# A change to a kernel

A Trainium2 kernel in Tile for eight cores. Each change is traced through the code before it is run; then its result is given, and at the end why.

## The inputs

From the reference program:

~~~python
D_MODEL = 1024
BATCH = 1
SEQ = 512
DEPTH = 1
GDN_HEADS = 8
GDN_HEAD_DIM = 128
GDN_WIDTH = GDN_HEADS * GDN_HEAD_DIM
CONV_WIDTH = 4
GDN_CHUNK = 64
FOX_HEADS = 16
FOX_HEAD_DIM = 64
FOX_WIDTH = FOX_HEADS * FOX_HEAD_DIM
FOX_BLOCK = 128
D_FF = -(-8 * D_MODEL // (3 * 256)) * 256
EPS = 1e-6
IN_SPLITS = (
    GDN_WIDTH, GDN_WIDTH, GDN_WIDTH,
    GDN_WIDTH,
    GDN_HEADS, GDN_HEADS,
    FOX_WIDTH, FOX_WIDTH, FOX_WIDTH,
    FOX_HEADS,
    FOX_WIDTH,
    D_MODEL, D_MODEL,
)
D_IN = sum(IN_SPLITS)
kernel_name = "hybrid_gdn_fox_gated_merge"
_drawn_inputs = setup_float32
def setup_float32(seed: int = 0) -> dict:
    key = jax.random.key(0)
    ks = jax.random.split(key, 20)
    f32 = jnp.float32
    def dense(k, fan_in, fan_out):
        return jax.random.normal(k, (DEPTH, fan_in, fan_out), f32) * fan_in ** -0.5
    def gain(k, n):
        return 1.0 + 0.02 * jax.random.normal(k, (DEPTH, n), f32)
    x = jax.random.normal(ks[0], (BATCH, SEQ, D_MODEL), f32)
    dt = jnp.exp(jax.random.uniform(ks[5], (DEPTH, GDN_HEADS), f32,
                                    minval=np.log(1e-3), maxval=np.log(1e-1)))
    return {
        "x": x,
        "norm_mix_w": gain(ks[1], D_MODEL),
        "w_in": dense(ks[2], D_MODEL, D_IN),
        "conv_w": jax.random.normal(ks[3], (DEPTH, CONV_WIDTH, 3 * GDN_WIDTH), f32) * CONV_WIDTH ** -0.5,
        "a_log": jnp.log(jax.random.uniform(ks[4], (DEPTH, GDN_HEADS), f32, minval=1.0, maxval=16.0)),
        "dt_bias": dt + jnp.log(-jnp.expm1(-dt)),
        "gdn_norm_w": gain(ks[6], GDN_HEAD_DIM),
        "fox_f_bias": jax.random.uniform(ks[7], (DEPTH, FOX_HEADS), f32, minval=1.0, maxval=4.0),
        "w_branch_a": dense(ks[8], GDN_WIDTH, D_MODEL),
        "w_branch_b": dense(ks[9], FOX_WIDTH, D_MODEL),
        "w_out": dense(ks[10], D_MODEL, D_MODEL),
        "norm_ffn_w": gain(ks[11], D_MODEL),
        "w_gate": dense(ks[12], D_MODEL, D_FF),
        "w_up": dense(ks[13], D_MODEL, D_FF),
        "w_down": dense(ks[14], D_FF, D_MODEL),
        "norm_final_w": 1.0 + 0.02 * jax.random.normal(ks[15], (D_MODEL,), f32),
    }
def setup_float32(seed=0):
    import zlib
    import numpy as np
    out = dict(_drawn_inputs(seed))
    spreads = {}
    factors = {'norm_mix_w': 4.354, 'gdn_norm_w': 8.0, 'norm_ffn_w': 13.378, 'norm_final_w': 8.189}
    for name, (base, spread) in spreads.items():
        noise = np.random.default_rng([zlib.crc32(name.encode()), seed]).standard_normal(out[name].shape)
        drawn = base * np.exp(spread * noise) if base else spread * noise
        out[name] = __import__('jax').numpy.asarray(drawn.astype(out[name].dtype))
    for name, factor in factors.items():
        out[name] = (out[name] * factor).astype(out[name].dtype)
    return out
def setup_inputs():
    return {k: jnp.asarray(v).astype(jnp.bfloat16) for k, v in setup_float32(0).items()}
~~~

## The kernel

This version passes the check below.

~~~python
import numpy as np
import ml_dtypes
from concourse import mybir, bass
AF = mybir.ActivationFunctionType
OP = mybir.AluOpType
BF = mybir.dt.bfloat16
F32 = mybir.dt.float32
AX = ("core_a", "core_b", "hbm")
GRP = [list(range(8))]
def input_shard_spec():
    return {
        "w_gate": (None, None, AX),
        "w_up": (None, None, AX),
        "w_down": (None, AX, None),
        "a_log": (None, AX),
        "dt_bias": (None, AX),
        "fox_f_bias": (None, AX),
    }
def _consts():
    i = np.arange(128)
    ident = np.eye(128)
    triu = (i[:, None] <= i[None, :]).astype(np.float32)
    sl = (i[:, None] > i[None, :]).astype(np.float32)
    cm = np.where(i[None, :] > i[:, None], -1e30, 0.0)
    masks = []
    for b in (1, 2, 4, 8, 16, 32, 64):
        j, c = i[:, None], i[None, :]
        m = (j // (2 * b) == c // (2 * b)) & ((c // b) % 2 == 1) & ((j // b) % 2 == 0)
        masks.append(m.astype(np.float32))
    big = np.stack([triu, sl, cm] + masks, 1).reshape(128, -1)
    return ident.astype(ml_dtypes.bfloat16), big.astype(ml_dtypes.bfloat16)
def kernel(tc, ins, outs):
    nc = tc.nc
    x = ins["x"][0]
    out = outs[0][0]
    w = ins["w_in"][0]
    V, A, PE, G = nc.vector, nc.scalar, nc.tensor, nc.gpsimd
    c_id, c_big = _consts()
    t_id = nc.inline_tensor(c_id, name="c_id")
    t_big = nc.inline_tensor(c_big, name="c_big")
    pid = nc.sync.partition_id()
    def mm(o, l, r, start, stop, tr=False):
        return PE.matmul(o, l, r, start=start, stop=stop, skip_group_check=True, is_transpose=tr or None)
    def act(o, i, f, **k):
        return A.activation(o, i, f, **k)
    def table(name):
        A.preload_act_table_set(name)
    NLE, EXP = "natural_log_exp_and_others", "exp_and_others"
    ET = mybir.EngineType
    with tc.sbuf_pool(name="sb", bufs=1) as sb, tc.psum_pool(name="ps", bufs=1) as ps, \
            tc.manual_schedule(engines={ET.PE, ET.Activation, nc.vector.engine, nc.sync.engine}):
        def T(shape, dt, name, tag=None, bufs=None):
            tag = tag or SHARE.get(name)
            if tag is None:
                return sb.tile(shape, dt, name=name)
            return sb.tile(shape, dt, name=name, tag=tag, bufs=bufs or 1)
        SHARE = {}
        for tag, names in (
                ("xt0", "lnx0"), ("xt1", "rb0"), ("xt2", "rb1"),
                ("w_k", "dn00"), ("w_v", "dn01"), ("w_q", "dn10"), ("w_z", "dn11"),
                ("w_fq", "rd00"), ("w_fk", "rd01"), ("w_fv", "rd10"), ("w_fo", "rd11"),
                ("cb0", "junk1"), ("cb1", "junk3"), ("kq", "junk0"), ("uw", "junk2"),
                ("L3", "fw10"), ("L4", "fw11"), ("L5", "rso0"), ("L6", "rso1"), ("xt3", "gu00 gu02 gu11"), ("th_k", "thz"), ("th_v", "tho"), ("egb", "sq_q"),
                ("L0", "gu01"), ("L1", "gu10"), ("L2", "gu12"),
                ("PT", "fall"), ("xn0", "HT0"), ("xn1", "HT1")):
            for n in [tag] + names.split():
                SHARE[n] = tag
        _n = [0]
        def P(tag, shape, dt=F32):
            _n[0] += 1
            return ps.tile(shape, dt, name=f"{tag}{_n[0]}", tag=tag, bufs={"tu": 3, "y": 2, "x": 3}[tag])
        zero = T([128, 512], BF, "zero")
        V.memset(zero[:], 0.0)
        eps = T([128, 2], F32, "eps")
        V.memset(eps[:, 0:1], 1e-6)
        V.memset(eps[:, 1:2], 5.12e-10)
        ones = T([128, 128], BF, "ones")
        V.memset(ones[:], 1.0)
        ones1k = T([128, 128], BF, "ones1k")
        V.memset(ones1k[:], 1.0 / 1024)
        ones128 = T([128, 128], BF, "ones128")
        V.memset(ones128[:], 1.0 / 128)
        half4 = T([128, 4], F32, "half4")
        V.memset(half4[:], -0.5)
        sgn = T([128, 4, 4], F32, "sgn")
        V.memset(sgn[:], -1.0)
        V.memset(sgn[:, :, 0:1], 1.0)
        coef = T([128, 4], F32, "coef")
        V.memset(coef[:], -1.0)
        cwr = T([128, 128], BF, "cwr")
        nfr = T([128, 128], BF, "nfr")
        nrow = T([128, 128], BF, "nrow")
        bias4 = T([128, 4], BF, "bias4")
        V.memset(bias4[:], 0.0)
        warm = P("tu", [128, 512])
        def keep_warm(n):
            for _ in range(n):
                mm(warm[:], zero[:, 0:128], zero[:], True, True)
        table(NLE)
        xt = [T([128, 1024], BF, f"xt{i}") for i in range(4)]
        ident = T([128, 128], BF, "ident")
        big = T([128, 10, 128], BF, "big")
        alog = T([128, 1], BF, "alog")
        w4 = T([128, 8, 4], BF, "w4")
        apid = nc.scalar.partition_id()
        nc.scalar.dma_start(out=nrow[0:8, :], in_=ins["norm_mix_w"][0].rearrange("(k p) -> k p", p=128))
        for c in (1, 2, 0):
            nc.scalar.dma_start(out=cwr[4 * c:4 * c + 4, :], in_=ins["conv_w"][0][:, bass.ds(apid * 128 + 1024 * c, 128)])
        nc.gpsimd.dma_start(out=bias4[:, 0:1], in_=ins["dt_bias"][0:1, 0:1].partition_broadcast(128))
        nc.gpsimd.dma_start(out=bias4[:, 2:4], in_=ins["fox_f_bias"][0:1, 0:2].partition_broadcast(128))
        nc.gpsimd.dma_start(out=alog[:], in_=ins["a_log"][0:1, 0:1].partition_broadcast(128))
        nc.gpsimd.dma_start(out=nfr[0:8, :], in_=ins["norm_ffn_w"][0].rearrange("(k p) -> k p", p=128))
        nc.gpsimd.dma_start(out=nfr[8:16, :], in_=ins["norm_final_w"].rearrange("(k p) -> k p", p=128))
        nc.gpsimd.dma_start(out=nfr[16:17, :], in_=ins["gdn_norm_w"][0:1, :])
        for i in range(2):
            nc.sync.dma_start(out=xt[i][:], in_=x[i * 128:(i + 1) * 128, :])
        nc.sync.dma_start(out=ident[:], in_=t_id[:, :])
        for i in range(2, 4):
            nc.sync.dma_start(out=xt[i][:], in_=x[i * 128:(i + 1) * 128, :])
        ws = {}
        def load_w(name, off):
            t = T([128, 8, 128], BF, "w_" + name)
            nc.sync.dma_start(out=t[:], in_=w[:, bass.ds(pid * 128 + off, 128)].rearrange("(k p) c -> p k c", p=128))
            ws[name] = t
        load_w("k", 1024)
        nc.sync.dma_start(out=w4[:, :, 0:1], in_=w[:, bass.ds(pid + 4096, 1)].rearrange("(k p) c -> p k c", p=128))
        nc.sync.dma_start(out=w4[:, :, 1:2], in_=w[:, bass.ds(pid + 4104, 1)].rearrange("(k p) c -> p k c", p=128))
        nc.sync.dma_start(out=w4[:, :, 2:4], in_=w[:, bass.ds(pid * 2 + 7184, 2)].rearrange("(k p) c -> p k c", p=128))
        nc.sync.dma_start(out=big[:].rearrange("p a b -> p (a b)"), in_=t_big[:, :])
        load_w("fk", 5136)
        load_w("v", 2048)
        load_w("q", 0)
        load_w("fq", 4112)
        load_w("z", 3072)
        load_w("fv", 6160)
        load_w("fo", 7200)
        xm = T([128, 1024], BF, "xm")
        V.memset(xm[64:128, :], 0.0)
        wa = T([128, 8, 1024], BF, "wa")
        wb = T([128, 8, 1024], BF, "wb")
        wo = T([128, 8, 1024], BF, "wo")
        wg = T([128, 8, 384], BF, "wg")
        wu = T([128, 8, 384], BF, "wu")
        wd = T([128, 3, 1024], BF, "wd")
        V.memset(wg[:, :, 352:384], 0.0)
        V.memset(wu[:, :, 352:384], 0.0)
        V.memset(wd[96:128, 2, :], 0.0)
        TRIU, SL, CM = big[:, 0, :], big[:, 1, :], big[:, 2, :]
        MASK = [big[:, 3 + i, :] for i in range(7)]
        keep_warm(9)
        xn = [T([128, 2, 8, 128], BF, f"xn{i}") for i in range(2)]
        xnT = [xn[i // 2][:, i % 2, :, :] for i in range(4)]
        ssx = T([128, 4], F32, "ssx")
        lnx = T([128, 4], F32, "lnx")
        rsx = T([128, 4], F32, "rsx")
        cols = T([128, 40], F32, "cols")
        nmw, cwc, nfw, nlw, gnw = cols[:, 0:8], cols[:, 8:20], cols[:, 20:28], cols[:, 28:36], cols[:, 36:37]
        pcl = P("tu", [128, 40])
        mm(pcl[:, 0:8], nrow[0:8, :], ident[0:8, 0:8], True, True)
        V.tensor_copy(cols[:, 0:8], pcl[:, 0:8])
        def flat(t):
            return t[:].rearrange("p a b -> p (a b)")
        def bcol(c, k, n=128):
            return c.unsqueeze(2).to_broadcast([128, k, n])
        pkh = [P("y", [128, 2, 128]) for _ in range(2)]
        def k_tile(i):
            for k in range(8):
                mm(pkh[i // 2][:, i % 2, :], ws["k"][:, k, :], xnT[i][:, k, :], i % 2 == 0 and k == 0, k == 7)
        dgs = []
        def x_scale(i):
            junk = T([128, 1024], BF, f"junk{i}")
            act(junk[:], xt[i][:], AF.Square, accum_out=ssx[:, i:i + 1])
            act(lnx[:, i:i + 1], ssx[:, i:i + 1], AF.Ln, scale=1.0 / 1024, bias=eps[:, 0:1])
            act(rsx[:, i:i + 1], lnx[:, i:i + 1], AF.Exp, scale=-0.5)
        def x_diag(i):
            dg = T([128, 128], BF, f"dg{i}", "dg", 2)
            V.tensor_scalar(dg[:], ident[:], rsx[:, i:i + 1], None, OP.mult)
            dgs.append(dg)
        def x_tr(i):
            pts = [P("x" if i % 2 == 0 else "tu", [128, 4, 128]) for _ in range(2)]
            for hh in range(2):
                for k in range(4):
                    mm(pts[hh][:, k, :], xt[i][:, (4 * hh + k) * 128:(4 * hh + k + 1) * 128], dgs[i][:], k == 0, True)
            return pts
        def x_ev(i, pts, hh, on_act):
            if on_act:
                for k in range(4):
                    act(xnT[i][:, 4 * hh + k, :], pts[hh][:, k, :], AF.Copy, scale=nmw[:, 4 * hh + k:4 * hh + k + 1])
            else:
                V.tensor_tensor(xnT[i][:, 4 * hh:4 * hh + 4, :], pts[hh][:], bcol(nmw[:, 4 * hh:4 * hh + 4], 4), OP.mult)
        pads = {}
        for name in ("k", "v", "q"):
            pads[name] = T([128, 3 + 512], BF, "pad_" + name)
            V.memset(pads[name][:, 0:3], 0.0)
        gt = T([128, 4, 4], F32, "gt")
        beta = T([128, 4], F32, "beta")
        gtri = T([128, 4, 128], BF, "gtri")
        ghl = T([128, 2, 4, 4], BF, "ghl")
        def g_tile(i):
            for k in range(8):
                mm(pg[:, i, :], xnT[i][:, k, :], w4[:, k, :], i == 0 and k == 0, k == 7)
        x_scale(0)
        x_diag(0)
        p0 = x_tr(0)
        keep_warm(3)
        x_scale(1)
        x_ev(0, p0, 0, False)
        x_diag(1)
        x_ev(0, p0, 1, False)
        p1 = x_tr(1)
        keep_warm(1)
        pcl2 = P("tu", [128, 40])
        mm(pcl2[:, 8:20], cwr[0:12, :], ident[0:12, 0:12], True, True)
        mm(pcl2[:, 20:37], nfr[0:17, :], ident[0:17, 0:17], False, True)
        act(coef[:, 0:1], alog[:], AF.Exp)
        x_scale(2)
        x_ev(1, p1, 0, False)
        V.tensor_copy(cols[:, 8:37], pcl2[:, 8:37])
        V.tensor_scalar(coef[:, 0:1], coef[:, 0:1], -1.0, None, OP.mult)
        x_scale(3)
        x_diag(2)
        x_ev(1, p1, 1, False)
        k_tile(0)
        p2 = x_tr(2)
        x_ev(2, p2, 0, False)
        k_tile(1)
        A.copy(pads["k"][:, 3:259], flat(pkh[0]))
        x_diag(3)
        p3 = x_tr(3)
        x_ev(2, p2, 1, False)
        x_ev(3, p3, 1, True)
        x_ev(3, p3, 0, False)
        pg = P("tu", [128, 4, 4])
        k_tile(2)
        for i in range(3):
            g_tile(i)
        diag = T([128, 12, 128], BF, "diag")
        for c in (1, 2, 0):
            G.tensor_tensor(diag[:, 4 * c:4 * c + 4, :], ident[:].unsqueeze(1).to_broadcast([128, 4, 128]),
                            bcol(cwc[:, 4 * c:4 * c + 4], 4), OP.mult)
        id2 = T([128, 128], BF, "id2")
        G.tensor_scalar(id2[:], ident[:], 2.0, None, OP.mult)
        hgw = T([128, 1], F32, "hgw")
        G.tensor_scalar(hgw[:], gnw, 0.5, None, OP.mult)
        hnfw = T([128, 8], F32, "hnfw")
        G.tensor_scalar(hnfw[:], nfw, 0.5, None, OP.mult)
        fq = [T([128, 512], BF, f"fq{h}") for h in range(2)]
        G.memset(fq[0][64:128, :], 0.0)
        G.memset(fq[1][0:64, :], 0.0)
        VV = [T([128, 4, 128], BF, f"V{h}") for h in range(2)]
        G.memset(VV[0][:, :, 64:128], 0.0)
        G.memset(VV[1][:, :, 0:64], 0.0)
        cqq = T([128, 128], BF, "cqq")
        G.memset(cqq[:], 1.28e-4)
        def proj_chunks(name, p, swap=False):
            for i in range(4):
                for k in range(8):
                    l, r = (xnT[i][:, k, :], ws[name][:, k, :]) if swap else (ws[name][:, k, :], xnT[i][:, k, :])
                    mm(p[:, i, :], l, r, i == 0 and k == 0, k == 7)
                if i < 3:
                    yield 0.55
        c2 = {}
        cb = [T([128, 512], F32, f"cb{h}") for h in range(2)]
        cdram = tc.dram_tile([8, 128], F32, name="cdram")
        dT = T([128, 4, 128], BF, "dT")
        ecol = T([128, 3, 4], F32, "ecol")
        sk = T([128, 4], F32, "sk")
        r2 = T([128, 4], F32, "r2")
        nbr2 = T([128, 4], F32, "nbr2")
        rk = T([128, 4], F32, "rk")
        lt = T([128, 4, 128], BF, "lt")
        Uf = []
        q2k = {}
        def gates():
            g_tile(3)
            zt = T([128, 4, 4], F32, "zt")
            na = T([128, 4, 4], F32, "na")
            V.tensor_tensor(zt[:], pg[:], bias4[:].unsqueeze(1).to_broadcast([128, 4, 4]), OP.add)
            V.scalar_tensor_tensor(flat(na), flat(zt), -1.0, flat(zt), OP.mult, OP.min)
            act(na[:], na[:], AF.Exp)
            act(na[:], na[:], AF.Ln, bias=1.0)
            V.tensor_tensor(zt[:], zt[:], sgn[:], OP.mult)
            V.scalar_tensor_tensor(flat(zt), flat(zt), 0.0, flat(na), OP.max, OP.add)
            V.tensor_tensor(gt[:], zt[:], coef[:].unsqueeze(1).to_broadcast([128, 4, 4]), OP.mult)
            table(EXP)
            act(beta[:], gt[:, :, 1], AF.Exp)
            G.tensor_copy(ghl[:, 0, :, :], gt[:].rearrange("p n j -> p j n"))
            G.tensor_tensor(ghl[:, 1, :, :], gt[:].rearrange("p n j -> p j n"), ghl[:, 0, :, :], OP.subtract)
            V.tensor_tensor(gtri[:], TRIU.unsqueeze(1).to_broadcast([128, 4, 128]), bcol(gt[:, :, 0], 4), OP.mult)
        def gdn():
            k2 = T([128, 4, 128], BF, "c2_k")
            sqk = T([128, 4, 128], BF, "sqk")
            c2["k"] = k2
            th = T([128, 512], BF, "th_k")
            pad = pads["k"]
            V.tensor_copy(pad[:, 259:515], flat(pkh[1]))
            gates()
            pcs = []
            def kconv(h):
                pc = P("tu", [128, 2, 128])
                for j in range(4):
                    mm(flat(pc), diag[:, 4 + j, :], pad[:, 256 * h + j:256 * h + j + 256], j == 0, j == 3)
                pcs.append(pc)
            kconv(0)
            yield 0.3
            kconv(1)
            yield 0.6
            pd = P("tu", [128, 4, 128])
            mm(pd[:], SL, gtri[:], True, True)
            yield 0.4
            for h in range(2):
                act(th[:, 256 * h:256 * h + 256], flat(pcs[h]), AF.Tanh, scale=0.5)
            act(dT[:], pd[:], AF.Exp)
            for h in range(2):
                sl = slice(256 * h, 256 * h + 256)
                V.scalar_tensor_tensor(flat(k2)[:, sl], th[:, sl], 1.0, flat(pcs[h]), OP.add, OP.mult)
                V.tensor_tensor(flat(sqk)[:, sl], flat(k2)[:, sl], flat(k2)[:, sl], OP.mult)
            pcol = P("y", [128, 5, 4])
            for i in range(2):
                g0, gf = ghl[:, i, 0, :], ghl[:, i, 2:4, :]
                mm(pcol[:, 0, :], TRIU, g0, i == 0, i == 1)
                mm(pcol[:, 1, :], SL, g0, False, i == 1)
                mm(pcol[:, 2, :], ones[:], g0, False, i == 1)
                mm(pcol[:, 3:5, :], TRIU, gf, False, False)
                for s in (1, 2, 3):
                    mm(pcol[:, 3:5, s:4], ones[:], gf[:, :, 0:4 - s], False, i == 1 and s == 3)
            act(ecol[:], pcol[:, 0:3, :], AF.Exp)
            negc = T([128, 8], F32, "negc")
            act(negc[:].rearrange("p (h n) -> p h n", h=2), pcol[:, 3:5, :], AF.Copy, scale=-1.0)
            nc.sync.dma_start(out=cdram[:].rearrange("m p -> p m"), in_=negc[:], allow_slow_non_contiguous=True)
            for h in range(2):
                nc.sync.dma_start(out=cb[h][:], in_=cdram[4 * h:4 * h + 4, :].rearrange("(o m) p -> o (m p)", o=1).partition_broadcast(128))
            load_w("ma", 8224)
            load_w("mb", 9248)
            for h in range(2):
                nc.sync.dma_start(out=xm[32 * h:32 * h + 32, :], in_=x[bass.ds(pid * 32 + 256 * h, 32), :])
            for t, nm in ((wb, "w_branch_b"), (wa, "w_branch_a"), (wo, "w_out")):
                for k in range(8):
                    nc.sync.dma_start(out=t[:, k, :], in_=ins[nm][0][k * 128:(k + 1) * 128, :])
            for h in range(2):
                for t, nm in ((wg, "w_gate"), (wu, "w_up")):
                    nc.sync.dma_start(out=t[:, 4 * h:4 * h + 4, 0:352],
                                      in_=ins[nm][0][512 * h:512 * h + 512, :].rearrange("(k p) c -> p k c", p=128))
            for f in range(3):
                n = 128 if f < 2 else 96
                nc.sync.dma_start(out=wd[0:n, f, :], in_=ins["w_down"][0][f * 128:f * 128 + n, :])
            yield 1.2
            pG = P("tu", [128, 4, 128])
            pss = P("y", [128, 4])
            for n in range(4):
                mm(pss[:, n:n + 1], sqk[:, n, :], ones[:, 0:1], n == 0, True)
            for n in range(4):
                mm(pG[:, n, :], k2[:, n, :], k2[:, n, :], n == 0, True)
            V.tensor_scalar(sk[:], pss[:], 4e-6, None, OP.add)
            V.reciprocal(r2[:], sk[:])
            V.scalar_tensor_tensor(nbr2[:], r2[:], -1.0, beta[:], OP.mult, OP.mult)
            G.tensor_tensor(rk[:], sk[:], half4[:], OP.pow)
            yield 0.6
            L = [None] + [T([128, 4, 128], BF, f"L{lv}") for lv in range(1, 7)]
            TUs = [[T([128, 4, 128], BF, f"tu{g}_{i}") for i in range(2)] for g in range(2)]
            idb = ident[:].unsqueeze(1).to_broadcast([128, 2, 128])
            for g in range(2):
                gs = slice(2 * g, 2 * g + 2)
                for n in (2 * g, 2 * g + 1):
                    V.scalar_tensor_tensor(lt[:, n, :], pG[:, n, :], nbr2[:, n:n + 1], dT[:, n, :], OP.mult, OP.mult)
                U1 = TUs[g][0][:, 2:4, :]
                V.tensor_tensor(U1, lt[:, gs, :], MASK[0].unsqueeze(1).to_broadcast([128, 2, 128]), OP.mult)
                V.tensor_tensor(U1, U1, idb, OP.add)
                for lv in (1, 2):
                    V.tensor_tensor(L[lv][:, gs, :], lt[:, gs, :], MASK[lv].unsqueeze(1).to_broadcast([128, 2, 128]), OP.mult)
            yield 2.2
            for lv in range(3, 7):
                G.tensor_tensor(L[lv][:], lt[:], MASK[lv].unsqueeze(1).to_broadcast([128, 4, 128]), OP.mult)
            TU = [P("tu", [128, 4, 128]) for _ in range(2)]
            for g in range(2):
                for c in range(2):
                    mm(TU[g][:, c, :], TUs[g][0][:, 2 + c, :], ident[:], c == 0, False)
                mm(TU[g][:, 2:4, :], ident[:], TUs[g][0][:, 2:4, :], False, False)
                (A.copy if g == 0 else V.tensor_copy)(TUs[g][0][:, 0:2, :], TU[g][:, 0:2, :])
                yield FILL
            for lv in range(1, 7):
                last = lv == 6
                Ys = [None, None]
                def ystage(g):
                    cur = TUs[g][(lv - 1) % 2]
                    pY = P("y", [128, 2, 128])
                    for c in range(2):
                        mm(pY[:, c, :], L[lv][:, 2 * g + c, :], cur[:, c, :], c == 0, True)
                    Y = T([128, 2, 128], BF, f"Y{lv}_{g}", f"Y{g}", 2)
                    (V.tensor_copy if g == 0 else A.copy)(Y[:], pY[:])
                    Ys[g] = Y
                def tstage(g):
                    cur, nxt, Y = TUs[g][(lv - 1) % 2], TUs[g][lv % 2], Ys[g]
                    for c in range(2):
                        if not last:
                            mm(TU[g][:, c, :], cur[:, 2 + c, :], Y[:, c, :], False, True)
                        mm(TU[g][:, 2 + c, :], Y[:, c, :], cur[:, 2 + c, :], False, True)
                    o = 2 if last else 0
                    (A.copy if g == 0 else V.tensor_copy)(nxt[:, o:4, :], TU[g][:, o:4, :])
                for st in (ystage, tstage):
                    for g in range(2):
                        st(g)
                        yield FILL
            Uf.extend(TUs[n // 2][0][:, 2 + n % 2, :] for n in range(4))
        FILL = 0.5
        hrinv = T([128, 4], F32, "hrinv")
        br = T([128, 4], F32, "br")
        esr = T([128, 4], F32, "esr")
        egb = T([128, 4, 128], BF, "egb")
        qe = T([128, 4, 128], BF, "qe")
        vk = T([128, 4, 2, 128], BF, "vk")
        kq = T([128, 4, 2, 128], BF, "kq")
        dTm = T([128, 4, 128], BF, "dTm")
        sq_q = T([128, 512], BF, "sq_q")
        zz = T([128, 512], BF, "zz")
        live = {}
        def proj(name, swap=False):
            def g():
                p = live[name] = P("x", [128, 4, 128])
                yield from proj_chunks(name, p, swap)
                yield 0.55
            return g
        def pad_ev(name):
            return lambda: A.copy(pads[name][:, 3:], flat(live[name]))
        def conv(s, name):
            def g():
                pc = live["c" + name] = P("x", [128, 512])
                for j in range(4):
                    mm(pc[:], diag[:, s * 4 + j, :], pads[name][:, j:j + 512], j == 0, j == 3)
                yield 1.05
            return g
        def conv_ev(name):
            def f():
                pc = live["c" + name]
                th = T([128, 512], BF, "th_" + name)
                act(th[:], pc[:], AF.Tanh, scale=0.5)
                o = c2[name] = T([128, 4, 128], BF, "c2_" + name)
                V.scalar_tensor_tensor(flat(o), th[:], 1.0, pc[:], OP.add, OP.mult)
            return f
        def trans(nm):
            def g():
                p = live["t" + nm] = P("x", [128, 4, 128], BF)
                for n in range(4):
                    mm(p[:, n, :], c2[nm][:, n, :], ident[:], True, True, tr=True)
                yield 0.27
            return g
        def pk_ev():
            V.scalar_tensor_tensor(hrinv[:], sk[:], 0.5, rk[:], OP.mult, OP.mult)
            V.tensor_tensor(br[:], beta[:], rk[:], OP.mult)
            V.tensor_tensor(esr[:], ecol[:, 1, :], rk[:], OP.mult)
            G.tensor_tensor(dTm[:], dT[:], TRIU.unsqueeze(1).to_broadcast([128, 4, 128]), OP.mult)
            V.tensor_tensor(vk[:, :, 1, :], live["tk"][:], bcol(ecol[:, 0, :], 4), OP.mult)
            V.tensor_tensor(kq[:, :, 0, :], live["tk"][:], bcol(esr[:], 4), OP.mult)
        def pv_ev():
            for n in range(4):
                act(vk[:, n, 0, :], live["tv"][:, n, :], AF.Copy, scale=hrinv[:, n:n + 1])
        def pe():
            p = live["e"] = P("x", [128, 4, 128])
            mm(p[:], ones[:], gtri[:], True, True)
            yield 0.27
        def pe_ev():
            act(egb[:], live["e"][:], AF.Exp)
            G.tensor_tensor(qe[:], c2["q"][:], egb[:], OP.mult)
            G.tensor_tensor(sq_q[:], flat(c2["q"]), flat(c2["q"]), OP.mult)
        def pqk():
            p = live["qk"] = P("x", [128, 4, 128])
            for n in range(4):
                mm(p[:, n, :], c2["k"][:, n, :], c2["q"][:, n, :], n == 0, True)
            yield 0.27
        def pqk_ev():
            for n in range(4):
                V.scalar_tensor_tensor(kq[:, n, 1, :], live["qk"][:, n, :], rk[:, n:n + 1], dTm[:, n, :], OP.mult, OP.mult)
        fkT = T([128, 512], BF, "fkT")
        def fk_ev():
            A.copy(fkT[:], flat(live["fk"]))
        def fq_ev():
            p = live["fq"]
            act(fq[0][0:64, :], flat(p)[0:64], AF.Copy, scale=0.125)
            act(fq[1][64:128, :], flat(p)[64:128], AF.Copy, scale=0.125)
        def fv_ev():
            p = live["fv"]
            for h in range(2):
                A.copy(VV[h][:, :, 64 * h:64 * h + 64], p[:, :, 64 * h:64 * h + 64])
        def z_ev():
            p = live["z"]
            thz = T([128, 512], BF, "thz")
            act(thz[:], flat(p), AF.Tanh, scale=0.5)
            V.scalar_tensor_tensor(zz[:], thz[:], 1.0, flat(p), OP.add, OP.mult)
        def fo_ev():
            tho = live["tho"] = T([128, 512], BF, "tho")
            act(tho[:], flat(live["fo"]), AF.Tanh, scale=0.5)
        pkb = T([128, 8, 64], BF, "pkb")
        pka = T([128, 8, 3, 64], BF, "pka")
        def mg_ev(j, nm):
            def f():
                act(pka[:, :, 1 + j, :].rearrange("p s (h f) -> p h s f", h=2), flat(live[nm]).rearrange("p (h s f) -> p h s f", h=2, s=8), AF.Tanh, scale=0.5)
                if nm == "mb":
                    table(NLE)
            return f
        def pipe(items):
            pend = None
            for it in items:
                g, ev = it if isinstance(it, tuple) else (it, None)
                first = True
                for c in g():
                    yield c
                    if first and pend:
                        pend()
                        pend = None
                    first = False
                pend = ev
            if pend:
                pend()
        nmx = T([128, 2, 4], F32, "nmx")
        sm = T([128, 2, 4], F32, "sm")
        rsm = T([128, 2, 4], F32, "rsm")
        PT = T([128, 2, 4, 512], BF, "PT")
        pms = {}
        def fS(n):
            W = 128 * (n + 1)
            def g():
                if W <= 256:
                    st = P("x", [128, 2, 256])
                for h in range(2):
                    s = st[:, h, :] if W <= 256 else P("x", [128, 512])[:]
                    live["s", h] = s
                    mm(s[:, 0:W], fq[h][:, n * 128:n * 128 + 128], fkT[:, 0:W], h == 0 or W > 256, False)
                    mm(s[:, n * 128:W], ident[:], CM, False, True)
                yield 0.3 + 0.135 * n
            def ev():
                for h in range(2):
                    s = live["s", h]
                    so = T([128, 512], F32, f"so{h}{n}", "so", 2)
                    V.tensor_tensor_reduce(so[:, 0:W], s[:, 0:W], cb[h][:, 0:W], -1.0, 1e30, OP.add, OP.min, accum_out=nmx[:, h, n:n + 1])
                    Pm = pms[h] = T([128, 512], BF, f"P{h}{n}", "Pm", 3)
                    act(Pm[:, 0:W], so[:, 0:W], AF.Exp, scale=-1.0, bias=nmx[:, h, n:n + 1], accum_out=sm[:, h, n:n + 1])
                for h in range(2):
                    V.reciprocal(rsm[:, h, n:n + 1], sm[:, h, n:n + 1])
                    V.tensor_scalar(pms[h][:, 0:W], pms[h][:, 0:W], rsm[:, h, n:n + 1], 0.5, OP.mult, OP.mult)
            return g, ev
        def fP(n):
            W = 128 * (n + 1)
            def g():
                pp = live["pp"] = P("x", [128, 2, 4, 128], BF)
                for h in range(2):
                    for m in range(n + 1):
                        mm(pp[:, h, m, :], pms[h][:, m * 128:m * 128 + 128], ident[:], True, True, tr=True)
                yield 0.14 * (n + 1)
            def ev():
                A.copy(PT[:, :, 0:n + 1, n * 128:n * 128 + 128], live["pp"][:, :, 0:n + 1, :])
            return g, ev
        def fV(half):
            q0 = 256 * half
            def g():
                pob = live["pob", half] = P("x", [128, 256])
                todo = [(h, m) for m in range(2 * half + 2) for h in range(2)]
                for i, (h, m) in enumerate(todo):
                    lo = max(q0, 128 * m)
                    mm(pob[:, lo - q0:256], VV[h][:, m, :], PT[:, h, m, lo:q0 + 256], i == 0, i == len(todo) - 1)
                yield 0.4 + 0.4 * half
            def ev():
                V.scalar_tensor_tensor(pkb[:, :, 32 * half:32 * half + 32], live["tho"][:, q0:q0 + 256].rearrange("p (s f) -> p s f", s=8), 1.0,
                                       live["pob", half][:].rearrange("p (s f) -> p s f", s=8), OP.add, OP.mult)
            return g, ev
        uw = T([128, 4, 2, 128], BF, "uw")
        at = T([128, 4, 128], BF, "at")
        ct = T([128, 4, 128], BF, "ct")
        S = [None] + [T([128, 128], BF, f"S{i}") for i in (1, 2, 3)]
        oa = [pka[:, :, 0, 32 * h:32 * h + 32] for h in range(2)]
        def gdn_uw(half):
            n0 = 2 * half
            for c in range(2):
                pu = P("tu", [128, 2, 128])
                mm(pu[:], Uf[n0 + c], vk[:, n0 + c, :, :], True, True)
                if c == 0:
                    V.tensor_scalar(uw[:, n0, :, :], pu[:], br[:, n0:n0 + 1], None, OP.mult)
                else:
                    act(uw[:, n0 + 1, :, :], pu[:], AF.Copy, scale=br[:, n0 + 1:n0 + 2])
            yield 0.5
        def gdn_tail_a(half):
            n0 = 2 * half
            pS = P("tu", [128, 2, 128])
            poa = P("tu", [128, 2, 128])
            if half == 0:
                pac = P("tu", [128, 2, 128])
                mm(pS[:, 0, :], kq[:, 0, 0, :], uw[:, 0, 0, :], True, True)
                mm(pac[:], uw[:, 1, 1, :], kq[:, 1, :, :], True, True)
                A.copy(S[1][:], pS[:, 0, :])
                V.scalar_tensor_tensor(at[:, 1, :], ident[:], ecol[:, 2, 1:2], pac[:, 0, :], OP.mult, OP.subtract)
                V.tensor_tensor(ct[:, 1, :], qe[:, 1, :], pac[:, 1, :], OP.subtract)
                mm(poa[:, 0, :], uw[:, 0, 0, :], kq[:, 0, 1, :], True, True)
                mm(poa[:, 1, :], uw[:, 1, 0, :], kq[:, 1, 1, :], False, False)
                mm(pS[:, 1, :], kq[:, 1, 0, :], uw[:, 1, 0, :], False, False)
                yield 0.6
                mm(pS[:, 1, :], at[:, 1, :], S[1][:], False, True)
                A.copy(S[2][:], pS[:, 1, :])
                mm(poa[:, 1, :], S[1][:], ct[:, 1, :], False, True)
            else:
                pac = P("tu", [128, 2, 128])
                pac3 = P("y", [128, 128])
                mm(pac[:], uw[:, 2, 1, :], kq[:, 2, :, :], True, True)
                mm(pac3[:], uw[:, 3, 1, :], kq[:, 3, 1, :], True, True)
                V.scalar_tensor_tensor(at[:, 2, :], ident[:], ecol[:, 2, 2:3], pac[:, 0, :], OP.mult, OP.subtract)
                V.tensor_tensor(ct[:, 2, :], qe[:, 2, :], pac[:, 1, :], OP.subtract)
                V.tensor_tensor(ct[:, 3, :], qe[:, 3, :], pac3[:], OP.subtract)
                mm(poa[:, 0, :], uw[:, 2, 0, :], kq[:, 2, 1, :], True, False)
                mm(poa[:, 1, :], uw[:, 3, 0, :], kq[:, 3, 1, :], False, False)
                mm(pS[:, 0, :], kq[:, 2, 0, :], uw[:, 2, 0, :], True, False)
                yield 0.6
                mm(pS[:, 0, :], at[:, 2, :], S[2][:], False, True)
                A.copy(S[3][:], pS[:, 0, :])
                mm(poa[:, 0, :], S[2][:], ct[:, 2, :], False, True)
                yield 0.5
                mm(poa[:, 1, :], S[3][:], ct[:, 3, :], False, True)
            lo = 256 * half
            sq_o = T([128, 256], BF, f"sq_o{half}")
            act(sq_o[:], flat(poa), AF.Square)
            og = T([128, 256], BF, f"og{half}")
            V.scalar_tensor_tensor(og[:], flat(poa), hgw[:], zz[:, lo:lo + 256], OP.mult, OP.mult)
            tails[half] = sq_o, og
            yield 0.6
        tails = {}
        def gdn_tail_b(half):
            lo = 256 * half
            sq_o, og = tails[half]
            prs = P("tu", [128, 256])
            mm(prs[:], cqq[:], sq_q[:, lo:lo + 256], True, False)
            mm(prs[:], ones128[:], sq_o[:], False, True)
            rso = T([128, 256], F32, f"rso{half}")
            act(rso[:], prs[:], AF.Ln, bias=eps[:, 1:2])
            rsb = T([128, 256], BF, f"rsb{half}")
            act(rsb[:], rso[:], AF.Exp, scale=-0.5)
            V.tensor_tensor(oa[half], og[:].rearrange("p (s f) -> p s f", s=8), rsb[:].rearrange("p (s f) -> p s f", s=8), OP.mult)
            yield 0.3
        def drain(*gens):
            gens = list(gens)
            while gens:
                for g in list(gens):
                    try:
                        next(g)
                    except StopIteration:
                        gens.remove(g)
        def seq(*gens):
            for g in gens:
                yield from g
        def par(*gens):
            gens = list(gens)
            while gens:
                for g in list(gens):
                    try:
                        yield next(g)
                    except StopIteration:
                        gens.remove(g)
        def weave(main, fill):
            t = 0.0
            for dt_ in main:
                t += dt_
                while t > 0:
                    c = next(fill, None)
                    if c is None:
                        t = 0.0
                        break
                    t -= c
        eb = T([128, 8, 64], BF, "eb")
        ea = T([128, 8, 3, 64], BF, "ea")
        HT = [T([128, 8, 256], BF, f"HT{h}") for h in range(2)]
        rb = [T([128, 8, 32], F32, f"rb{h}") for h in range(2)]
        h1 = [T([128, 8, 32], BF, f"h1{h}") for h in range(2)]
        def bcast(cc, i, dst, src, kind):
            kw = {"rearrange": "R p S f -> S p R f"} if kind == "a2a" else {"repeat": "R p f -> S p R f"}
            inc = cc.remote_dma_broadcast_einops(dst, src, remote_sem=cc.sems[i], **kw)
            cc.wait_inc(cc.sems[i], inc, acquire=[dst])
        def ymm(p, W_, r, start):
            for mt in range(8):
                for k in range(8):
                    mm(p[:, mt, :], W_[:, k, mt * 128:mt * 128 + 128], r(k), start and mt == 0 and k == 0, k == 7)
                if mt % 2:
                    yield 0.4
        def yphase(cc):
            pyb = P("x", [128, 8, 64])
            yield from ymm(pyb, wb, lambda k: eb[:, k, :], True)
            yb2 = T([128, 8, 64], BF, "yb2")
            V.scalar_tensor_tensor(yb2[:], ea[:, :, 2, :], 1.0, pyb[:], OP.add, OP.mult)
            php = [P("y", [128, 8, 32]) for _ in range(2)]
            for h in range(2):
                for mt in range(8):
                    mm(php[h][:, mt, :], xm[:, mt * 128:mt * 128 + 128], id2[:, 32 * h:32 * h + 32], mt == 0, False)
            pya = [P("tu", [128, 4, 64]) for _ in range(2)]
            ya2 = T([128, 8, 64], BF, "ya2")
            y2 = T([128, 8, 64], BF, "y2")
            for b in range(2):
                for m in range(4):
                    for k in range(8):
                        mm(pya[b][:, m, :], wa[:, k, (4 * b + m) * 128:(4 * b + m + 1) * 128], ea[:, k, 0, :], m == 0 and k == 0, k == 7)
                kb = slice(4 * b, 4 * b + 4)
                V.scalar_tensor_tensor(ya2[:, kb, :], ea[:, kb, 1, :], 1.0, pya[b][:], OP.add, OP.mult)
                V.tensor_tensor(y2[:, kb, :], ya2[:, kb, :], yb2[:, kb, :], OP.add)
                yield 1.1
            h1w = [T([128, 8, 32], BF, f"h1w{h}") for h in range(2)]
            sqh = [T([128, 8, 32], BF, f"sqh{h}") for h in range(2)]
            rh = [T([128, 32], F32, f"rh{h}") for h in range(2)]
            def stats(h):
                prh = P("tu", [128, 32])
                for mt in range(8):
                    mm(prh[:], ones1k[:], sqh[h][:, mt, :], mt == 0, mt == 7)
                act(rh[h][:], prh[:], AF.Ln, bias=eps[:, 0:1])
                act(rh[h][:], rh[h][:], AF.Exp, scale=-0.5)
                bcast(cc, 3 + 2 * h, rb[h][:], rh[h][:], "ag")
            for h in range(2):
                for b in range(2):
                    for mt in range(8):
                        for k in range(4 * b, 4 * b + 4):
                            mm(php[h][:, mt, :], wo[:, k, mt * 128:mt * 128 + 128], y2[:, k, 32 * h:32 * h + 32], False, k == 7)
                    yield 0.8
                V.tensor_tensor(h1w[h][:], php[h][:], bcol(hnfw[:], 8, 32), OP.mult)
                bcast(cc, 2 + 2 * h, HT[h][:], flat(h1w[h]), "ag")
                act(sqh[h][:], php[h][:], AF.Square, scale=0.5)
                act(h1[h][:], php[h][:], AF.Copy, scale=0.5)
                if h == 1:
                    stats(0)
            keep_warm_y(2)
            stats(1)
        def keep_warm_y(n):
            wt = P("x", [128, 512])
            for _ in range(n):
                mm(wt[:], zero[:, 0:128], zero[:], True, True)
        aT = {}
        def ffn_f(half, f):
            p = P(("tu", "x")[f % 2], [128, 2, 256])
            for j, W_ in enumerate((wg, wu)):
                for k in range(8):
                    mm(p[:, j, :], W_[:, k, f * 128:f * 128 + 128], HT[half][:, :, k * 32:k * 32 + 32], j == 0 and k == 0, k == 7)
                    if k == 3:
                        yield 0.5
                if j == 0:
                    yield 0.5
            gu = T([128, 2, 256], BF, f"gu{half}{f}")
            V.tensor_tensor(gu[:], p[:], flat(rb[half]).unsqueeze(1).to_broadcast([128, 2, 256]), OP.mult)
            tg = T([128, 256], BF, f"tg{half}{f}", "tg", 2)
            act(tg[:], gu[:, 0, :], AF.Tanh, scale=0.5)
            pr = T([128, 256], BF, f"pr{half}{f}", "pr", 2)
            V.tensor_tensor(pr[:], gu[:, 0, :], gu[:, 1, :], OP.mult)
            af = T([128, 256], BF, f"a{half}{f}")
            V.scalar_tensor_tensor(af[:], tg[:], 1.0, pr[:], OP.add, OP.mult)
            aT[half, f] = af
            yield 0.5
        rd = [[T([128, 8, 128], BF, f"rd{h}{j}") for j in range(2)] for h in range(2)]
        fall_ = T([128, 2, 8, 256], BF, "fall")
        fall = [fall_[:, h, :, :] for h in range(2)]
        fin = [None, None]
        def down(half, cc, s0):
            for j in range(2):
                dn = T([128, 8, 4, 32], BF, f"dn{half}{j}")
                for qq in range(2):
                    p = P("x", [128, 2, 256])
                    for f in range(3):
                        for c in range(2):
                            mt = 2 * (2 * qq + c) + j
                            mm(p[:, c, :], wd[:, f, mt * 128:mt * 128 + 128], aT[half, f][:], f == 0 and c == 0, f == 2)
                    o = dn[:, :, 2 * qq:2 * qq + 2, :].rearrange("p s q t -> p q s t")
                    i = p[:].rearrange("p q (s t) -> p q s t", s=8)
                    if qq == 0:
                        V.tensor_scalar(o, i, 0.5, None, OP.mult)
                    else:
                        act(o, i, AF.Copy, scale=0.5)
                    yield 0.8
                bcast(cc, s0 + j, rd[half][j][:], dn[:].rearrange("p s q t -> p s (q t)"), "a2a")
        def final(half, cc, s0):
            fn = P("y", [128, 2, 4, 32])
            for j in range(2):
                mm(fn[:, j, :, :], ident[:], h1[half][:].rearrange("p (q j) f -> p j q f", j=2)[:, j, :, :], j == 0, False)
            for j in range(2):
                for R in range(8):
                    mm(fn[:, j, :, :], ident[:], rd[half][j][:, R, :], False, R == 7)
                yield 0.55
            sqf = T([128, 2, 4, 32], BF, f"sqf{half}")
            act(sqf[:], fn[:], AF.Square)
            fw1 = T([128, 2, 4, 32], F32, f"fw1{half}")
            for j in range(2):
                V.tensor_tensor(fw1[:, j, :, :], fn[:, j, :, :], nlw.rearrange("p (q j) -> p j q", j=2)[:, j, :].unsqueeze(2).to_broadcast([128, 4, 32]), OP.mult)
            yield 0.6
            prf = P("x", [128, 32])
            for j in range(2):
                for q in range(4):
                    mm(prf[:], ones1k[:], sqf[:, j, q, :], j + q == 0, j + q == 4)
            rf = T([128, 32], F32, f"rf{half}")
            act(rf[:], prf[:], AF.Ln, bias=eps[:, 0:1])
            act(rf[:], rf[:], AF.Exp, scale=-0.5)
            fw = T([128, 2, 4, 32], BF, f"fw{half}")
            V.tensor_tensor(fw[:].rearrange("p j q t -> p (j q) t"), fw1[:].rearrange("p j q t -> p (j q) t"), rf[:].unsqueeze(1).to_broadcast([128, 8, 32]), OP.mult)
            yield 1.2
            pf = P("x", [128, 2, 128], BF)
            for j in range(2):
                mm(pf[:, j, :], fw[:, j, :, :].rearrange("p q t -> p (q t)"), ident[:], True, True, tr=True)
            fo_ = T([128, 2, 128], BF, f"fo_{half}")
            V.tensor_copy(fo_[:], pf[:])
            bcast(cc, s0, fall[half], flat(fo_), "ag")
            o = out[256 * half:256 * half + 256, :].rearrange("(r t) (q f) -> q t r f", t=32, q=4)
            for q in range(4):
                nc.sync.dma_start(out=o[q], in_=fall[half][32 * q:32 * q + 32, :, :])
            yield 0.1
        k_tile(3)
        fill = pipe([(proj("fk"), fk_ev), (proj("v"), pad_ev("v")), (trans("k"), pk_ev), (proj("q"), pad_ev("q")), (conv(2, "v"), conv_ev("v")),
                     (proj("fq"), fq_ev), (conv(0, "q"), conv_ev("q")), (trans("v"), pv_ev),
                     fS(0), (proj("z"), z_ev), fP(0), fS(1), (proj("fo"), fo_ev), fP(1), (pe, pe_ev), (pqk, pqk_ev), fS(2),
                     (proj("ma"), mg_ev(0, "ma")), fP(2), fS(3), (proj("mb"), mg_ev(1, "mb")), (proj("fv", True), fv_ev), fP(3),
                     fV(0), fV(1)])
        weave(seq(gdn(), gdn_uw(0), gdn_uw(1), gdn_tail_a(0), gdn_tail_a(1)), fill)
        drain(fill)
        with tc.collective(replica_groups=GRP, sems=6,
                           shared_outs=[eb[:], ea[:].rearrange("p a b c -> p a (b c)")] + [t[:] for t in HT + rb]) as cc:
            bcast(cc, 0, eb[:], pkb[:], "a2a")
            drain(par(gdn_tail_b(0), gdn_tail_b(1)))
            bcast(cc, 1, ea[:].rearrange("p r j f -> p r (j f)"), pka[:].rearrange("p r j f -> p r (j f)"), "a2a")
            drain(yphase(cc))
        table(EXP)
        with tc.collective(replica_groups=GRP, sems=6,
                           shared_outs=[t[:] for t in rd[0] + rd[1]] + fall) as cc:
            drain(seq(ffn_f(0, 0), ffn_f(0, 1), ffn_f(0, 2)))
            f10 = ffn_f(1, 0)
            weave(down(0, cc, 0), f10)
            drain(seq(f10, ffn_f(1, 1), ffn_f(1, 2)))
            table(NLE)
            fl = final(0, cc, 4)
            next(fl)
            next(fl)
            d1 = down(1, cc, 2)
            drain(par(d1, fl))
            drain(final(1, cc, 5))
~~~

## The check

Each version is built for the chip and then run in the instruction-level simulator with its race detector on. The run must end, and the outputs must be finite and agree with the reference within bounds. A version can fail by a data race, a semaphore race, a deadlock, NaN or inf, wrong values, a read of memory that it has not written, or a refusal by the build. The simulator fills memory that was never written with NaN and refuses most reads of bytes that still belong to an earlier tile. Tile gives a tile its slot at its first write; tiles of one tag take their slots in the order in which the code first writes them, while other ready work may be reordered; a deadlock over slots is found when the kernel is built.

## Change 1, to the kernel above

~~~diff
--- before.py
+++ after.py
@@ -414,6 +414,7 @@
         sq_q = T([128, 512], BF, "sq_q")
         zz = T([128, 512], BF, "zz")
         live = {}
+        done = set()
         def proj(name, swap=False):
             def g():
                 p = live[name] = P("x", [128, 4, 128])
@@ -454,6 +455,7 @@
         def pv_ev():
             for n in range(4):
                 act(vk[:, n, 0, :], live["tv"][:, n, :], AF.Copy, scale=hrinv[:, n:n + 1])
+            done.add("v")
         def pe():
             p = live["e"] = P("x", [128, 4, 128])
             mm(p[:], ones[:], gtri[:], True, True)
@@ -462,6 +464,7 @@
             act(egb[:], live["e"][:], AF.Exp)
             G.tensor_tensor(qe[:], c2["q"][:], egb[:], OP.mult)
             G.tensor_tensor(sq_q[:], flat(c2["q"]), flat(c2["q"]), OP.mult)
+            done.add("e")
         def pqk():
             p = live["qk"] = P("x", [128, 4, 128])
             for n in range(4):
@@ -470,6 +473,7 @@
         def pqk_ev():
             for n in range(4):
                 V.scalar_tensor_tensor(kq[:, n, 1, :], live["qk"][:, n, :], rk[:, n:n + 1], dTm[:, n, :], OP.mult, OP.mult)
+            done.add("qk")
         fkT = T([128, 512], BF, "fkT")
         def fk_ev():
             A.copy(fkT[:], flat(live["fk"]))
@@ -486,6 +490,7 @@
             thz = T([128, 512], BF, "thz")
             act(thz[:], flat(p), AF.Tanh, scale=0.5)
             V.scalar_tensor_tensor(zz[:], thz[:], 1.0, flat(p), OP.add, OP.mult)
+            done.add("z")
         def fo_ev():
             tho = live["tho"] = T([128, 512], BF, "tho")
             act(tho[:], flat(live["fo"]), AF.Tanh, scale=0.5)
@@ -568,6 +573,7 @@
         S = [None] + [T([128, 128], BF, f"S{i}") for i in (1, 2, 3)]
         oa = [pka[:, :, 0, 32 * h:32 * h + 32] for h in range(2)]
         def gdn_uw(half):
+            yield from gate("v")
             n0 = 2 * half
             for c in range(2):
                 pu = P("tu", [128, 2, 128])
@@ -577,7 +583,11 @@
                 else:
                     act(uw[:, n0 + 1, :, :], pu[:], AF.Copy, scale=br[:, n0 + 1:n0 + 2])
             yield 0.5
+        def gate(*names):
+            while not all(n in done for n in names):
+                yield 0.5
         def gdn_tail_a(half):
+            yield from gate("e", "qk", "z")
             n0 = 2 * half
             pS = P("tu", [128, 2, 128])
             poa = P("tu", [128, 2, 128])
@@ -801,10 +811,9 @@
             yield 0.1
         k_tile(3)
         fill = pipe([(proj("fk"), fk_ev), (proj("v"), pad_ev("v")), (trans("k"), pk_ev), (proj("q"), pad_ev("q")), (conv(2, "v"), conv_ev("v")),
-                     (proj("fq"), fq_ev), (conv(0, "q"), conv_ev("q")), (trans("v"), pv_ev),
-                     fS(0), (proj("z"), z_ev), fP(0), fS(1), (proj("fo"), fo_ev), fP(1), (pe, pe_ev), (pqk, pqk_ev), fS(2),
-                     (proj("ma"), mg_ev(0, "ma")), fP(2), fS(3), (proj("mb"), mg_ev(1, "mb")), (proj("fv", True), fv_ev), fP(3),
-                     fV(0), fV(1)])
+                     (proj("fq"), fq_ev), (conv(0, "q"), conv_ev("q")), (proj("z"), z_ev), (trans("v"), pv_ev), fS(0),
+                     (proj("fo"), fo_ev), fP(0), fS(1), (proj("ma"), mg_ev(0, "ma")), fP(1), (pe, pe_ev), (pqk, pqk_ev), fS(2),
+                     (proj("mb"), mg_ev(1, "mb")), fP(2), fS(3), (proj("fv", True), fv_ev), fP(3), fV(0), fV(1)])
         weave(seq(gdn(), gdn_uw(0), gdn_uw(1), gdn_tail_a(0), gdn_tail_a(1)), fill)
         drain(fill)
         with tc.collective(replica_groups=GRP, sems=6,
~~~

### Trace

1. The hunks in order.
 - `done = set()`: a Python set, no device memory.
 - `done.add("v")` in `pv_ev`, `"e"` in `pe_ev`, `"qk"` in `pqk_ev`, `"z"` in `z_ev`: build-time marks after each evacuation is emitted.
 - `yield from gate("v")` heads `gdn_uw`; it precedes the `pu` tiles (tag tu) and the reads of `vk`.
 - `gate` is defined, and `yield from gate("e", "qk", "z")` heads `gdn_tail_a`; it precedes `kq`, `qe` and `zz` reads.
 - The `fill` list: `z` moves ahead of `trans("v")`, `fo` ahead of `fP(0)`, `ma` ahead of `fP(1)`, `mb` ahead of `fP(2)`; `fv` now follows `fS(3)` directly. PSUM tag x (3 slots) and tags th_k, th_v, Pm and so are touched by order.

2. Names. `gate` is defined below `gdn_uw`, but both are generators that start only inside `weave`, after both definitions. `done` is created before every callback runs. No other `gate` or `done` exists; `gates` is a different name. This closes.

3. Can `gate` spin for ever at build time? `weave` adds 0.5 per gate yield and draws from `fill` while `t > 0`, so fill always advances. In `pipe`, an item's `ev` runs when the next item is resumed after its first yield, and the last by `if pend: pend()`. All four names belong to items in the list. Fill costs up to `trans("v")`: 2.2 + 2.2 + 0.27 + 2.2 + 1.05 + 2.2 + 1.05 + 2.2 + 0.27 = 13.64; `pv_ev` follows `fS(0)`'s 0.3, so about 13.94. `gdn` yields 5.3 plus 26 × 0.5 = 18.3. The "v" gate is already open on arrival.
 For the tail: fS(0) 13.94, fo 16.14, fP(0) 16.28, fS(1) 16.72, ma 18.92, fP(1) 19.20, pe 19.47, pqk 19.74, fS(2) 20.31. Main arrives near 19.3, so `gate` yields a few times until `pqk_ev` runs after `fS(2)`'s first yield. It ends, with fill far from exhausted (about 27.6 in all).

4. Is a tail operand read before its write is emitted? `kq[:, n, 1, :]` is written in `pqk_ev`, `qe` in `pe_ev`, `zz` in `z_ev`; all three are gated. `kq[:, :, 0, :]`, `vk[:, :, 1, :]`, `br` and `hrinv` come from `pk_ev`, third in the list and unmoved, long before `pv_ev`. `vk[:, :, 0, :]` is gated by "v". Program order therefore has every writer first, and Tile derives the waits from it.

5. The inputs of the moved items. `proj("z")` reads `ws["z"]`, loaded at the start. `trans("v")` reads `c2["v"]`, set by `conv_ev("v")` on the first yield of `proj("fq")`. `conv_ev("q")` now runs at `proj("z")`'s first yield, before `pe_ev` and `pqk` need `c2["q"]`. `proj("ma")` needs `ws["ma"]`, set by `load_w("ma", 8224)` in `gdn` before its `yield 1.2`, that is near main time 1.3; the fill reaches ma at 16.7. `fS(0)` reads `fq`, written by `fq_ev` at `conv("q")`'s first yield, `fkT` much earlier, and `cb` from DMAs emitted at that same point of `gdn`. All are emitted first.

6. The attention chain. Each `fP(n)` needs `pms` from `fS(n)`'s ev, which needs one item between them. Pairs: fS(0), fo, fP(0); fS(1), ma, fP(1); fS(2), mb, fP(2); fS(3), fv, fP(3). In each the ev runs at the first yield of the item between. Could `pms` be replaced too early? `fS(1)`'s ev runs in ma, after `fP(0)` emitted its transposes; likewise later. Pm has 3 slots: the third is free, and the next is released by `fP(0)`'s matmuls, already emitted.
 `fv_ev` runs at `fP(3)`'s first yield, ahead of `fV(0)`, which reads `VV`. `fP(3)`'s ev runs at `fV(0)`'s first yield, ahead of `fV(1)`, which needs `PT` columns 256 to 511. `fV(0)` reads only m = 0 and 1 with columns written by fP(0) and fP(1). `live["tho"]` is set by `fo_ev` in `fP(0)`.

7. PSUM slots, tag x, 3 slots: can PE wait for a slot whose release stands behind it in the code? Ordinary neighbours hold two tiles at most. The wide cases:
 - `fS(2)`, W = 384: two tiles. When h1 is written, `pqk`'s tile is unreleased and h0 is live: three. `pe`'s tile was released by `pe_ev`, emitted before `fS(2)` began.
 - first chunk of mb: h0, h1 and mb make three; `pqk_ev` was emitted before mb began.
 - `fP(2)`: mb and fP(2) make two, since `fS(2)`'s ev ran at mb's first yield.
 - `fS(3)`: fP(2), h0, h1 make three; `mg_ev` for mb ran at fP(2)'s yield.
 - fv: h0, h1, fv make three; fP(2)'s ev was emitted before it.
 Never four. Main uses only tu and y until `yphase`, so the two streams cannot hold each other's slots. Within `gdn_tail_a` the tu count stays at pS, poa, pac, all three; a gate only delays the first write.

8. Shared SBUF slots. th_k holds `th_k` then `thz`. `th_k` is written and last read in `gdn` before the `yield 1.2`, near main time 1.3; `z_ev` is emitted near 13.6, so order and release hold. th_v holds `th_v`, written in `conv_ev("v")`, then `tho`: order kept. egb then `sq_q` lie within `pe_ev`, in unchanged order; `qe` reads egb before `sq_q` takes the slot. Both are GpSimd operations on SBUF, so no PSUM operand reaches that engine.

9. Activation tables. `mg_ev(1, "mb")` ends with `table(NLE)`. Does a Tanh now follow it? z, fo and ma come earlier, and mb's own Tanh precedes the load. `fS(3)`'s Exp now comes after it. ScalarE's set page in the Trainium skill lists exp together with ln in `natural_log_exp_and_others`, and `x_scale` already runs Square, Ln and Exp under NLE. The tail's Copy and Square, if emitted after the load, are the same functions. Here no function is missing.

10. PSUM bank conflicts. The PSUM page of the Trainium skill warns that two engines on one bank and quadrant collide. The reordered items each own a whole-bank tile of tag x, and `gate` splits no accumulation group; evacuations depend on the matmuls of the same tile, which Tile orders. `pka` columns 1 and 2 are written by `mg_ev`, column 0 by `gdn_tail_b` after `drain(fill)`, before the broadcast.

11. Weighing. No fault was met. The arithmetic is the same, in another issue order. The riskiest new access is the read of `kq`, `qe` and `zz` in `gdn_tail_a(0)`, since fill arrives at `pqk` at 19.74, later than main at 19.3; it is closed by `yield from gate("e", "qk", "z")`. Second is tag x around `fS(2)` and `fS(3)`, which tops out at three of three slots. The forecast is a pass.

Verdict before the run: it passes the check (chance of passing: 94 in 100).

### Result

The version passed the check.

## Why change 1 passed

A near version read memory that it had not written, or went out of bounds:

~~~text
concourse.bass_interp.WorkerFailure: Worker process crashed during simulation: 1 (exit code 1), 2 (exit code 1), 3 (exit code 1), 4 (exit code 1), 5 (exit code 1), 6 (exit code 1), 7 (exit code 1), 8 (exit code 1)
Worker 1 raised RuntimeError: Attempt to read data for sbuf tensor kq_388 (id: 86) accessed memory that's potentially conflicting with
- junk0_215 (line 56, id: 54)
(The other workers' errors are in this exception's `raised`, and on stderr.)
~~~

From that version to this one:

~~~diff
--- before.py
+++ after.py
@@ -415,4 +415,5 @@
         zz = T([128, 512], BF, "zz")
         live = {}
+        done = set()
         def proj(name, swap=False):
             def g():
@@ -455,4 +456,5 @@
             for n in range(4):
                 act(vk[:, n, 0, :], live["tv"][:, n, :], AF.Copy, scale=hrinv[:, n:n + 1])
+            done.add("v")
         def pe():
             p = live["e"] = P("x", [128, 4, 128])
@@ -463,4 +465,5 @@
             G.tensor_tensor(qe[:], c2["q"][:], egb[:], OP.mult)
             G.tensor_tensor(sq_q[:], flat(c2["q"]), flat(c2["q"]), OP.mult)
+            done.add("e")
         def pqk():
             p = live["qk"] = P("x", [128, 4, 128])
@@ -471,4 +474,5 @@
             for n in range(4):
                 V.scalar_tensor_tensor(kq[:, n, 1, :], live["qk"][:, n, :], rk[:, n:n + 1], dTm[:, n, :], OP.mult, OP.mult)
+            done.add("qk")
         fkT = T([128, 512], BF, "fkT")
         def fk_ev():
@@ -487,4 +491,5 @@
             act(thz[:], flat(p), AF.Tanh, scale=0.5)
             V.scalar_tensor_tensor(zz[:], thz[:], 1.0, flat(p), OP.add, OP.mult)
+            done.add("z")
         def fo_ev():
             tho = live["tho"] = T([128, 512], BF, "tho")
@@ -569,4 +574,5 @@
         oa = [pka[:, :, 0, 32 * h:32 * h + 32] for h in range(2)]
         def gdn_uw(half):
+            yield from gate("v")
             n0 = 2 * half
             for c in range(2):
@@ -578,5 +584,9 @@
                     act(uw[:, n0 + 1, :, :], pu[:], AF.Copy, scale=br[:, n0 + 1:n0 + 2])
             yield 0.5
+        def gate(*names):
+            while not all(n in done for n in names):
+                yield 0.5
         def gdn_tail_a(half):
+            yield from gate("e", "qk", "z")
             n0 = 2 * half
             pS = P("tu", [128, 2, 128])
~~~

The easiest place to break is the first read of `kq[:, :, 1, :]`, in `gdn_tail_a(0)`: `mm(pac[:], uw[:, 1, 1, :], kq[:, 1, :, :], True, True)` reads both halves of `kq`, and `kq[:, n, 1, :]` is written only in `pqk_ev`. In the kernel before the change, order alone protected it: by the `yield` costs `fS(2)`, whose first yield lets `pqk_ev` run, ends at 18.105 of fill, below the 19.3 that the main stream has spent when the tail starts. Moving `ma`, 2.2, ahead of `fP(1)` puts `pqk` at 19.735 and `fS(2)` at 20.305. At 19.3 the fill has come only as far as `pe`, at 19.465; neither `pe_ev` nor `pqk_ev` has run.

`yield from gate("e", "qk", "z")` makes the tail wait. An evacuation, but for the last item's, runs only when the fill is resumed after the next item's first yield. The first 0.5 yield draws `pqk` and `fS(2)` and runs `pe_ev`; the second, at 20.3, draws nothing because the fill stands at 20.305; the third resumes `fS(2)`, which runs `pqk_ev`. Both evacuations are then in the code before the read, and Tile orders them.

The near version lacks the gate. Its message names `kq_388` against `junk0_215`. `SHARE` puts `kq` and `junk0` in one slot, so the unwritten half still holds `junk0`. The pair is named; only `gdn_tail_a` reads `kq`, and in code order this matmul is the first to read the unwritten half. On the chip (not run) the matmul would take stale bytes. The rule is the checker's: it refuses most reads of bytes that still belong to an earlier tile.

The trace in hindsight. Steps 3 and 4 decided it: they compare the fill's position with the main stream's and close `kq`, `qe` and `zz` by the gate. Step 3's "so `gate` yields a few times until `pqk_ev` runs" is true: recounted, it yields three times, since drawing `fS(2)` runs only `pe_ev` and `pqk_ev` waits for the next draw. One phrase of step 3 is loose: "so fill always advances" does not hold for each yield, because the second gate yield leaves `t` at -0.005 and draws nothing; the third does. The gate's ending and the totals 13.94, 18.3, 19.3 and 27.6 hold. The pass settles the doubts about slots of tag x, the shared SBUF slots and the Exp after `table(NLE)` for the checker, not for the chip. No step rested on a left-out line.

To carry over. When items of a fill list woven by cost are moved, add up the costs to see whether each evacuation is still emitted before the main stream's first read of its tile; if one is not, a gate that names it makes the main stream wait.
